# A change to a kernel

A Trainium2 kernel in raw Bass for eight cores. Each change is traced through the code before it is run; then its result is given, and at the end why.

## The inputs

From the reference program:

~~~python
D_MODEL = 1024
BATCH = 4
SEQ = 4096
DEPTH = 1
HGRN_HEADS = 4
HGRN_KEY_DIM = 128
HGRN_VAL_DIM = (D_MODEL // 2) // HGRN_HEADS
HGRN_KEY_WIDTH = HGRN_HEADS * HGRN_KEY_DIM
HGRN_WIDTH = HGRN_HEADS * HGRN_VAL_DIM
CHUNK = 64
POOL_WINDOWS = (2, 4, 8, 16)
POOL_GROUPS = len(POOL_WINDOWS)
POOL_WIDTH = D_MODEL - HGRN_WIDTH
POOL_GROUP_DIM = POOL_WIDTH // POOL_GROUPS
POOL_MAX_W = max(POOL_WINDOWS)
MIX_WIDTH = HGRN_WIDTH + POOL_WIDTH
IN_WIDTH = 2 * HGRN_KEY_WIDTH + 2 * HGRN_WIDTH + POOL_WIDTH
MEM_LEN = 256
XATTN_HEADS = 4
XATTN_HEAD_DIM = D_MODEL // XATTN_HEADS
D_FF = 4 * D_MODEL
EPS = 1e-6
def setup_inputs(seed: int = 0) -> dict:
    key = jax.random.key(seed)
    ks = jax.random.split(key, 24)
    f32 = jnp.float32
    def dense(k, shape, fan_in):
        return jax.random.normal(k, shape, f32) * (fan_in ** -0.5)
    def gain(k, shape):
        return 1.0 + 0.02 * jax.random.normal(k, shape, f32)
    return {
        "x": jax.random.normal(ks[0], (BATCH, SEQ, D_MODEL), f32),
        "mem": jax.random.normal(ks[1], (BATCH, MEM_LEN, D_MODEL), f32),
        "norm_mix_g": gain(ks[2], (DEPTH, D_MODEL)),
        "w_in": dense(ks[3], (DEPTH, D_MODEL, IN_WIDTH), D_MODEL),
        "lb_logits": 0.5 * jax.random.normal(ks[4], (DEPTH + 1, HGRN_KEY_WIDTH), f32),
        "hgrn_norm_g": gain(ks[5], (DEPTH, HGRN_HEADS, HGRN_VAL_DIM)),
        "w_pool": dense(ks[6], (DEPTH, POOL_GROUPS, POOL_GROUP_DIM, POOL_GROUP_DIM), POOL_GROUP_DIM),
        "pool_scale": gain(ks[7], (DEPTH, POOL_WIDTH)),
        "w_out": dense(ks[8], (DEPTH, MIX_WIDTH, D_MODEL), MIX_WIDTH),
        "norm_x_g": gain(ks[9], (DEPTH, D_MODEL)),
        "norm_mem_g": gain(ks[10], (DEPTH, D_MODEL)),
        "w_xq": dense(ks[11], (DEPTH, D_MODEL, XATTN_HEADS, XATTN_HEAD_DIM), D_MODEL),
        "w_xk": dense(ks[12], (DEPTH, D_MODEL, XATTN_HEADS, XATTN_HEAD_DIM), D_MODEL),
        "w_xv": dense(ks[13], (DEPTH, D_MODEL, XATTN_HEADS, XATTN_HEAD_DIM), D_MODEL),
        "w_xo": dense(ks[14], (DEPTH, XATTN_HEADS, XATTN_HEAD_DIM, D_MODEL), D_MODEL),
        "norm_ffn_g": gain(ks[15], (DEPTH, D_MODEL)),
        "w_ff1": dense(ks[16], (DEPTH, D_MODEL, D_FF), D_MODEL),
        "w_ff2": dense(ks[17], (DEPTH, D_FF, D_MODEL), D_FF),
        "final_norm_g": gain(ks[18], (D_MODEL,)),
    }
~~~

## The kernel

This version passes the check below. Parts that the changes do not touch are left out, as marked.

~~~python
import contextlib
import numpy as np
import concourse.bass as bass
import concourse.mybir as mybir
from concourse.bass_utils import run_bass_kernel_spmd
F32 = mybir.dt.float32
BF16 = mybir.dt.bfloat16
AF = mybir.ActivationFunctionType
ALU = mybir.AluOpType
AX = mybir.AxisListType
D = 1024
NTOK = 2048
# ... lines 13 to 15 left out
NORMS = (["P0", "P1", "P2", "P3", "M", "m0", "m1", "m2", "m3"] + [f"X{a}" for a in range(4)]
         + [f"F{a}" for a in range(4)] + [f"Z{a}" for a in range(4)])
NI = {n: i for i, n in enumerate(NORMS)}
SUMMED = ("X1", "X2", "X3", "F0", "F1")
GAIN = {"P": G_MIX, "M": G_MEM, "m": G_MIX, "X": G_X, "F": G_FFN, "Z": G_FIN}
# ... lines 21 to 28 left out
def build_program():
# ... lines 30 to 55 left out
    with es:
        def sb(name, shape, dt):
            return es.enter_context(nc.sbuf_tensor("sb_" + name, list(shape), dt))
        def sem(name):
            return nc.alloc_semaphore(name=name)
# ... lines 61 to 63 left out
        ident = sb("ident", [128, 128], BF16)
# ... lines 65 to 134 left out
        PT = [view(60.5, 8192, BF16, "p (j t) -> p j t", j=8), view(32, 8192, BF16, "p (j t) -> p j t", j=8)]
        pe_f = [view(48 + 4 * i, 4096, F32, "p (h m) -> p h m", h=4) for i in range(2)]
        pn = [view(56 + 2 * i, 2048, BF16, "p (h m) -> p h m", h=4) for i in range(2)]
# ... lines 138 to 157 left out
        psum = es.enter_context(nc.psum_tensor("psum", [128, 8, 512], F32))
        bank = [psum[:, b, :] for b in range(8)]
        bank_bf = [psum[:, b, :].bitcast(BF16) for b in range(8)]
# ... lines 161 to 165 left out
        full = [sem(f"bank_full{b}") for b in range(8)]
# ... lines 167 to 190 left out
        s_nln = sem("norm_ln")
        s_rs = sem("norm_rs")
        s_hT = sem("hT")
        s_th = sem("tanh_f")
        s_ln = sem("log_f")
        s_scan = sem("scan")
        s_ext = sem("extract")
        s_sub = sem("sub")
        s_exs = sem("exp_small")
        s_ed = sem("exp_d")
        s_ec = sem("exp_c")
        s_q = sem("silu_q")
        s_g = sem("silu_g")
        s_qe = sem("qe")
        s_ke = sem("ke")
        s_q2 = sem("q2")
        s_qx = sem("qx")
        s_kx = sem("kx")
        s_kd = sem("kd")
        s_kdT = sem("kdT")
        s_va = sem("v_act")
        s_vd = sem("v_dve")
        s_sT = sem("sT")
        s_stp = sem("state_prefix")
        s_st = sem("state")
        s_sbf = sem("state_bf")
        s_osq = sem("o_sq")
        s_oln = sem("o_ln")
        s_oex = sem("o_rs")
        s_og = sem("o_gate")
        s_mix = sem("mixed")
        s_pb = sem("pbuf")
        s_pw = sem("pool_step")
        s_halo = sem("halo0")
        s_wps = sem("wps")
        s_wfa = sem("w_fold_act")
        s_wfd = sem("w_fold_dve")
        s_res = sem("resid")
        s_kva = sem("kv_act")
        s_kvd = sem("kv_dve")
        s_mx = sem("neg_max")
# ... lines 232 to 238 stand in the diff
            return 16 * m + 8 * (h // 2) + 2 * n + h % 2 + 1
        def hT_n(n, kc=7):
            return 8 * NI[n] + kc + 1
        def res_out(m, dc):
            return 8 * m + dc + 1
        def res_x(a, dc):
            return 32 + 8 * a + dc + 1
        def res_f(c, dc):
            return 64 + 8 * c + dc + 1
        def res_h(half, d2):
            return 64 + 8 * 15 + 4 * half + d2 + 1
        def pool_places():
            at, c = {}, 0
            for m in range(4):
                for g in range(4):
                    c += 1
                    at[m, g, "head"] = c
                for g in range(4):
                    c += g + 1
                    at[m, g, "sum"] = c
                    c += 2 if m == 0 else 1
                    at[m, g, "mean"] = c
                    c += 1
                    at[m, g, "pooled"] = c
                    c += 1
                    at[m, g, "halo"] = c
            return at
        pw = pool_places()
        fills = {}
        n_full = [0] * 8
        emptied = [[] for _ in range(8)]
        place = {}
        def pe_prog(pe):
            ring = {"G": [0, 1, 2], "P": [0, 1, 2, 3, 4, 5], "OB": [3, 4], "ST": [5, 6], "OS": [5, 6, 3, 4],
                    "OUT": [3, 4, 5, 6, 0, 1, 2], "L2": [2], "LO": [5, 6, 3, 4, 2], "L01": [0, 1], "L34": [3, 4], "S": [0, 1, 2, 3],
                    "X": [4, 5, 6], "F0": [0, 1, 2, 3], "F": [0, 1, 2, 3, 4, 5]}
            def take(key, name, *read):
                i = place.get(name, 0)
                place[name] = i + 1
                b = ring[name][i % len(ring[name])]
                for s, n in emptied[b]:
                    pe.wait_ge(s, n)
                emptied[b] = list(read)
                n_full[b] += 1
                fills[key] = (b, n_full[b])
                return b
            def need_hT(n, kc=7):
                pe.wait_ge(s_hT, hT_n(n, kc))
            def sums(n, kc):
# ... lines 288 to 292 left out
                elif n == "P0":
                    pe.wait_ge(s_sq0d if kc % 2 else s_sq0a, kc // 2 + 1)
                elif n == "P1" and kc % 2:
# ... lines 296 to 303 left out
            def proj(key, name, read, w, c0, src):
                b = take(key, name, read)
                for kc in range(8):
                    ins = pe.matmul(bank[b], w[:, kc, c0:c0 + 128], src[:, kc, :], start=(kc == 0), stop=(kc == 7))
                ins.then_inc(full[b], 1)
# ... lines 309 to 314 left out
            def v_proj(T, n, name):
                w = in_w(IN_V)
                b = take(("v", T, n), name, ((s_vd if n % 2 else s_va), 2 * T + n // 2 + 1))
# ... lines 318 to 320 left out
                ins.then_inc(full[b], 1)
# ... lines 322 to 324 left out
            def kd_T(T, p, name):
                b = take(("kdT", T, p), name, (s_kdT, 2 * T + p + 1))
                if T < 4:
                    pe.wait_ge(s_ke, 2 * T + p + 1)
                else:
                    pe.wait_ge(s_kd, 2 * (T - 4) + p + 1)
                for hh in range(2):
                    for n in range(4):
                        lo = 512 * hh + 128 * n
                        ins = pe.transpose(bank_bf[b][:, lo:lo + 128], (kdp[p] if T < 4 else kd)[:, hh, 128 * n:128 * n + 128], ident[:])
                ins.then_inc(full[b], 1)
            def prefix_states(T, p):
                need_v(T)
                pe.wait_ge(s_kdT, 2 * T + p + 1)
                b = take(("pf", T, p), "P", (s_stp, 4 * T + 2 * p + 2))
# ... lines 340 to 344 left out
                ins.then_inc(full[b], 1)
            def f_chunks(T):
                w = in_w(IN_F)
                bb = [take(("f", T, h), "P", (s_th, 4 * T + h + 1)) for h in range(2)]
                for kc in range(8):
                    need_hT(f"P{T}", kc)
                    for h in range(2):
                        ins = pe.matmul(bank[bb[h]], w[:, kc, 128 * h:128 * h + 128], hT[T % 2][:, kc, :], start=(kc == 0),
                                        stop=(kc == 7))
                        if kc == 7:
                            ins.then_inc(full[bb[h]], 1)
# ... lines 356 to 368 left out
            for T in range(1, 4):
# ... lines 370 to 373 left out
                elif T == 3:
# ... lines 375 to 394 left out
            b = take(("halo",), "P", (s_halo, 1))
# ... lines 396 to 399 left out
            ins.then_inc(full[b], 1)
            need_hT("M")
            def kv_proj(nm, w, place0):
                for jp in range(4):
                    if jp % 2 == 0:
                        pe.wait_ge(kv_in[nm][jp // 2], 16)
                    b = take((nm, jp), "P", ((s_kvd if jp % 2 else s_kva), place0 + jp // 2 + 1))
# ... lines 407 to 411 left out
                    ins.then_inc(full[b], 1)
# ... lines 413 to 421 left out
            def fold_attention():
# ... lines 423 to 426 left out
                for i in range(8):
                    h, mc = divmod(i, 2)
                    for half in range(2):
                        b = take(("VO", i, half), "P", ((s_kvd if half else s_kva), 4 + i + 1))
                        for e in range(2):
                            ins = pe.matmul(bank[b], vT[:, 2 * h + e, 128 * mc:128 * mc + 128], xo_w[half][:, 2 * h + e, :],
                                            start=(e == 0), stop=(e == 1))
                        ins.then_inc(full[b], 1)
                for dc in range(8):
                    if dc % 4 == 0:
                        pe.wait_ge(kv_in["xq"][dc // 4], 16)
                    for hp in range(2):
                        b = take(("A", dc, hp), "P", ((s_kvd if hp else s_kva), 12 + dc + 1))
# ... lines 440 to 445 left out
                        ins.then_inc(full[b], 1)
            def p_proj(m):
                w = in_w(IN_P)
                src = hT[m % 2]
                bb = [take(("p", m, g), "G", (s_pb, 4 * m + g + 1)) for g in range(3)]
                for kc in range(8):
                    need_hT(f"m{m}", kc)
                    for g in range(3):
                        ins = pe.matmul(bank[bb[g]], w[:, kc, 128 * g:128 * g + 128], src[:, kc, :], start=(kc == 0),
                                        stop=(kc == 7))
                        if kc == 7:
                            ins.then_inc(full[bb[g]], 1)
                proj(("p", m, 3), "G", (s_pb, 4 * m + 4), w, 384, src)
            def scores(m, h, name):
                b = take(("sc", m, h), name, (s_sT, 4 * m + h + 1))
                pe.wait_ge(s_ke, 2 * (4 + m) + h // 2 + 1)
                pe.wait_ge(s_qe, 4 * m + h + 1)
# ... lines 463 to 468 left out
                ins.then_inc(full[b], 1)
            def updates(m, p):
# ... lines 471 to 473 left out
                for hh in range(2):
                    h = 2 * p + hh
                    b = take(("st", m, h), "ST", (s_st, st_n(m, h, 3)))
# ... lines 477 to 479 left out
                    ins.then_inc(full[b], 1)
            def chain(m, p, name="OB"):
                ob = [take(("ob", m, 2 * p + hh), name, (s_og, 4 * m + 2 * p + hh + 1), (s_osq, 4 * m + 2 * p + hh + 1))
# ... lines 483 to 485 left out
                for n in range(4):
                    lo = 128 * n
                    for hh in range(2):
# ... lines 489 to 494 left out
                        if n == 3:
                            ins.then_inc(full[ob[hh]], 1)
            def o_sums(m, p):
                for hh in range(2):
                    h = 2 * p + hh
                    b = take(("os", m, h), "OS", (s_mix, 4 * m + h + 1))
                    pe.wait_ge(s_osq, 4 * m + h + 1)
                    pe.matmul(bank[b], ones[:], osq[:, hh, :], start=True, stop=True).then_inc(full[b], 1)
            def fold():
# ... lines 504 to 506 left out
                for g in range(4):
                    for half in range(2):
                        b = take(("wf", half, g), "G", ((s_wfd if half else s_wfa), g + 1))
                        pe.matmul(bank[b], wps[:, g, :], wreg[:, OUT0 + half, 4 + g, :], start=True,
                                  stop=True).then_inc(full[b], 1)
            def out_proj(m, dc, name):
                b = take(("out", m, dc), name, (s_res, res_out(m, dc)))
# ... lines 514 to 525 left out
                ins.then_inc(full[b], 1)
            def body(i):
                m = i - 1
                T = 4 + i
                nxt = f"m{i + 1}" if i < 3 else "X0"
# ... lines 531 to 555 left out
                chain(m, 0)
                head("q", 0)
                sums(nxt, 0)
                head("q", 1)
                sums(nxt, 1)
                kd_T(4 + m, 1, "G")
                scores(m, 2, "G")
                scores(m, 3, "G")
                head("q", 2)
                sums(nxt, 2)
                head("q", 3)
                sums(nxt, 3)
                updates(m, 1)
                head("g", 0)
                sums(nxt, 4)
                head("g", 1)
                sums(nxt, 5)
                if i == 1:
                    fold()
                chain(m, 1)
                o_sums(m, 0)
                head("g", 2)
                sums(nxt, 6)
                head("g", 3)
                sums(nxt, 7)
                o_sums(m, 1)
                for n in range(4):
                    v_proj(T, n, "G")
                if i < 3:
                    p_proj(i + 1)
                for dc in range(8):
                    out_proj(m, dc, "OUT")
            p_proj(0)
            for i in range(4):
                body(i)
            def att_scores(a, n, name, pairs=(0, 1)):
                need_hT(f"X{a}")
                pe.wait_ge(a_in, 16)
                k = 4 * a + n
                for hp in pairs:
                    b = take(("S", a, n, hp), name, (s_p, 4 * k + 2 * hp + 2))
                    for kc in range(8):
# ... lines 598 to 614 stand in the diff
                                    stop=(j == 7))
                ins.then_inc(full[b], 1)
            kd_T(7, 0, "L2")
            scores(3, 0, "L01")
            scores(3, 1, "L01")
            updates(3, 0)
            att_scores(0, 0, "L34")
            chain(3, 0, "L01")
            kd_T(7, 1, "L2")
            scores(3, 2, "ST")
# ... lines 625 to 640 stand in the diff
            def ff1(c, fc, name):
                q, a = divmod(c, 4)
                need_hT(f"F{a}")
                u = FFI["1", q, fc // 4]
                pe.wait_ge(ff_in[u], 16)
                proj(("ff1", c, fc), name, (s_relu, 8 * c + fc + 1), ffw[FFW[u][3]], 128 * (fc % 4), hf[a])
            def ff2(c, dc):
                q = c // 4
                u = FFI["2", q, dc // 4]
                pe.wait_ge(ff_in[u], 16)
                w = ffw[FFW[u][3]]
                b = take(("ff2", c, dc), "F", (s_res, res_f(c, dc)))
                for fc in range(8):
                    pe.wait_ge(s_u, 8 * c + fc + 1)
                    ins = pe.matmul(bank[b], w[:, fc, 128 * (dc % 4):128 * (dc % 4) + 128], uT[c % 2][:, fc, :],
                                    start=(fc == 0), stop=(fc == 7))
                ins.then_inc(full[b], 1)
# ... lines 658 to 680 stand in the diff
            for c in range(16):
                if c < 15:
                    for fc in range(8):
                        ff1(c + 1, fc, "F")
                        if c < 2:
                            sums(f"F{c + 2}", fc)
                if c < 15:
                    for dc in range(8):
                        ff2(c, dc)
                        if c > 12 and dc < 4:
                            sums(f"Z{c - 13}", 2 * dc)
                            sums(f"Z{c - 13}", 2 * dc + 1)
            def ff2_half(half, d2):
                b = take(("ff2h", half, d2), "F", (s_res, res_h(half, d2)))
                u = FFI["2", 3, d2 // 2]
                pe.wait_ge(ff_in[u], 16)
                w = ffw[FFW[u][3]]
                for j in range(2):
                    c0 = 128 * ((2 * d2 + j) % 4)
                    for fc in range(8):
                        pe.wait_ge(s_u, 8 * 15 + fc + 1)
                        ins = pe.matmul(bank[b][:, 256 * j:256 * j + 256], w[:, fc, c0:c0 + 128],
                                        uT[1][:, fc, 256 * half:256 * half + 256], start=(fc == 0), stop=(fc == 7))
                ins.then_inc(full[b], 1)
            def sums_half(half, d2):
                if d2 == 0:
                    need_hT(("Z1", "Z2")[half])
                pe.wait_ge(s_sqz, 24 + 4 * half + d2 + 1)
                for j in range(2):
                    ins = pe.matmul(bank[6 + half][:, 0:256], ones[:],
                                    sq[d2 % 2][:, 256 * j:256 * j + 256], start=(d2 == 0 and j == 0),
                                    stop=(d2 == 3 and j == 1))
                ins.then_inc(s_sum, 1)
            for d2 in range(4):
                ff2_half(0, d2)
                for kc in ((0, 1), (2, 3, 4), (5, 6, 7), ())[d2]:
                    sums("Z2", kc)
            for d2 in range(4):
                ff2_half(1, d2)
                sums_half(0, d2)
            for d2 in range(4):
                sums_half(1, d2)
        def act_prog(a):
            def wait_full(key):
                b, n = fills[key]
                a.wait_ge(full[b], n)
                return b
# ... lines 728 to 735 left out
            def tanh_f(T, h):
                if T >= 2:
                    a.wait_ge(s_ke, 2 * (T - 2 if T <= 4 else T - 1) + h // 2 + 1)
                b = wait_full(("f", T, h))
                a.activation(out=th_of(T)[:, h, :], in_=bank[b], func=AF.Tanh, scale=0.5).then_inc(s_th, 1)
            def ln_f(T, p):
                for h in (2 * p, 2 * p + 1):
# ... lines 743 to 746 left out
                    else:
                        a.wait_ge(s_scan, 4 * 4)
                        if T > 4:
                            a.wait_ge(s_qe, 4 * (T - 4) + h - 1)
                    a.activation(out=lb_of(T - 4, p)[:, h % 2, :], in_=th_of(T)[:, h, :], func=AF.Ln, scale=lsc[h],
                                 bias=lbi[h]).then_inc(s_ln, 1)
            def copy_v(T, n):
# ... lines 754 to 756 left out
                elif T:
                    wait_full(("ob", T - 5, 3))
                a.copy(vtok[:, n, :], bank[b]).then_inc(s_va, 1)
            def kdT_copy(T, p):
# ... lines 761 to 764 left out
                a.copy(kdT.rearrange("p h n k -> p (h n k)"), bank_bf[b]).then_inc(s_kdT, 1)
# ... lines 766 to 811 left out
            a.copy(halo[:].rearrange("p g t -> p (g t)"), bank[b][:, 0:64]).then_inc(s_halo, 1)
            def flat(ap, jp):
                return ap[:, 2 * jp:2 * jp + 2, :].rearrange("p j m -> p (j m)")
            for jp in (0, 2):
                b = wait_full(("xk", jp))
                a.copy(flat(kT, jp), bank[b]).then_inc(s_kva, 1)
            kdT_copy(3, 0)
            rs("m0")
            for jp in (0, 2):
                b = wait_full(("xv", jp))
                a.copy(flat(vT, jp), bank[b]).then_inc(s_kva, 1)
# ... lines 823 to 837 left out
            def copy_p(m, gs):
                for g in gs:
# ... lines 840 to 842 left out
                    else:
                        a.wait_ge(s_ke, 8)
                    a.copy(pbuf[g][:, 16:528], bank[b]).then_inc(s_pb, 1)
            def states_bf(m, p, n):
                for hh in range(2):
# ... lines 848 to 850 left out
                    elif m > 0:
# ... lines 852 to 857 left out
                    a.copy(sbf[:, hh, n, :], Sst[:, n % 2, h, :]).then_inc(s_sbf, 1)
            def o_square(m, p):
                for hh in range(2):
# ... lines 861 to 864 left out
                    elif m:
# ... lines 866 to 882 left out
            def silu_q(i, h):
                b = wait_full(("q", i, h))
                if i:
                    a.wait_ge(s_qe, 4 * (i - 1) + h + 1)
# ... lines 887 to 908 left out
            for i in range(1, 4):
                m = i - 1
                T = 4 + i
                nxt = f"m{i + 1}" if i < 3 else "X0"
# ... lines 913 to 930 left out
                for n in range(1, 4):
                    states_bf(m, 1, n)
                silu_g(i, 1)
                if i == 1:
                    for g in range(4):
                        b = wait_full(("wf", 0, g))
                        a.copy(wreg[:, OUT0, 4 + g, :], bank[b]).then_inc(s_wfa, 1)
                o_square(m, 1)
                silu_g(i, 2)
                silu_g(i, 3)
                if i == 3:
                    o_rms(m)
                else:
                    rs(nxt)
                copy_v(T, 0)
                ln_f(T, 0)
                copy_v(T, 2)
                if i == 3:
                    rs(nxt)
                else:
                    o_rms(m)
                if i < 3:
                    copy_p(i + 1, range(3))
                exps(i, 0)
                if i < 3:
                    copy_p(i + 1, (3,))
                ln_f(T, 1)
                exps(i, 1)
            def att_exp(at, n):
                k = 4 * at + n
                r = k % 2
                a.wait_ge(s_mx, k + 1)
                if at == 0 and n == 0:
                    for g in range(4):
                        a.wait_ge(s_pw, pw[3, g, "halo"])
                for h in range(4):
                    b = wait_full(("S", at, n, h // 2))
                    a.activation(out=pe_f[r][:, h, :], in_=bank[b][:, 256 * (h % 2):256 * (h % 2) + 256], func=AF.Exp,
                                 bias=stat[:, r, h:h + 1], accum_out=stat[:, r, 4 + h:5 + h]).then_inc(s_p, 1)
            def att_norm(at, n):
                k = 4 * at + n
# ... lines 972 to 990 stand in the diff
            att_exp(0, 0)
            o_square(3, 0)
            kdT_copy(7, 1)
            states_bf(3, 1, 0)
            att_norm(0, 0)
# ... lines 996 to 1026 stand in the diff
                b = wait_full(("ff1", c, fc))
                if i >= 3:
                    a.wait_ge(s_u, i - 2)
                a.activation(out=rtmp[i % 3], in_=bank[b], func=AF.Relu).then_inc(s_relu, 1)
            def final_squares(at):
                n = f"Z{at}"
                for kc in range(8):
                    a.wait_ge(s_res, res_f(12 + at, kc))
                    a.wait_ge(s_sum, 8 * NI[n] + kc - 1)
                    a.activation(out=sq[kc % 2], in_=xt[:, XSLOT[XT[at]], kc, :], func=AF.Square).then_inc(s_sqz, 1)
            for fc in range(8):
                if fc == 4:
                    rs("F1")
                relu(0, fc)
            for c in range(16):
                if c < 15:
                    for fc in range(8):
                        relu(c + 1, fc)
                if c < 2:
                    rs(f"F{c + 2}")
                if c > 12:
                    final_squares(c - 13)
                    rs(f"Z{c - 13}")
            for half in range(2):
                lo, hi = 256 * half, 256 * half + 256
                for d2 in range(4):
                    a.wait_ge(s_res, res_h(half, d2))
                    a.wait_ge(s_sum, 8 * NI["Z3"] + 4 * half + d2 - 1)
                    a.activation(out=sq[d2 % 2].rearrange("p (k t) -> p k t", k=2),
                                 in_=xt[:, XSLOT[XT[3]], 2 * d2:2 * d2 + 2, lo:hi], func=AF.Square).then_inc(s_sqz, 1)
                acc = bank[6 + half][:, 0:256]
                a.wait_ge(s_sum, 8 * NI["Z3"] + 4 * half + 4)
                a.activation(out=acc, in_=acc, func=AF.Ln, scale=1.0 / D, bias=EPS).then_inc(s_nln, 1)
                a.wait_ge(s_nln, NI["Z3"] + half + 1)
                a.activation(out=acc, in_=acc, func=AF.Exp, scale=-0.5).then_inc(s_rs, 1)
        def dve_prog(v):
            def wait_full(key):
                b, n = fills[key]
                v.wait_ge(full[b], n)
                return b
            def norm(n, src, dst, kcs=range(8)):
                w = 256 if n == "M" else 512
# ... lines 1069 to 1072 left out
            def copy_v(T, n):
# ... lines 1074 to 1076 left out
                elif T:
# ... lines 1078 to 1091 left out
            def scans_prefix(T, p):
                if T:
                    v.wait_ge(s_ke, 2 * (T - 1) + p + 1)
# ... lines 1095 to 1112 left out
            def kd_prefix(T, p):
# ... lines 1114 to 1118 left out
                ins.then_inc(s_ke, 1)
# ... lines 1120 to 1167 left out
            def mask_scores(m, h):
# ... lines 1169 to 1171 left out
                elif m:
# ... lines 1173 to 1180 left out
            def states(m, p):
                v.wait_ge(s_exs, 2 * (4 + m) + p + 1)
                for n in range(4):
                    for h in (2 * p, 2 * p + 1):
# ... lines 1185 to 1188 left out
                        elif m:
# ... lines 1190 to 1196 left out
            def o_gate(m, p):
                for h in (2 * p, 2 * p + 1):
# ... lines 1199 to 1201 left out
                    if h < 2:
                        v.wait_ge(s_ke, 2 * (4 + m) + 2)
# ... lines 1204 to 1219 left out
            def scan(i, h):
                v.wait_ge(s_ln, 4 * (4 + i) + h + 1)
                v.wait_ge(s_ke, 2 * (4 + i) + h // 2)
# ... lines 1223 to 1242 left out
            def mult_qe(i, h):
# ... lines 1244 to 1248 left out
                v.scalar_tensor_tensor(qe[:, h, :], qs[:, h, :], cq[h], lb_of(i, h // 2)[:, h % 2, :], ALU.mult,
                                       ALU.mult).then_inc(s_qe, 1)
            def mult_ke(i, p):
                v.wait_ge(s_ed, 2 * (4 + i) + p + 1)
                v.scalar_tensor_tensor(ke[:, 2 * p:2 * p + 2, :], th[:, 2 * p:2 * p + 2, :], -1.0, Db, ALU.add,
                                       ALU.mult).then_inc(s_ke, 1)
            def mult_kx(i, p):
                v.wait_ge(s_exs, 2 * (4 + i) + p + 1)
                v.wait_ge(s_ke, 2 * (4 + i) + p + 1)
# ... lines 1258 to 1279 left out
            for i in range(1, 4):
                m = i - 1
                T = 4 + i
                nxt = f"m{i + 1}" if i < 3 else "X0"
# ... lines 1284 to 1344 left out
            def att_max(a, n):
                k = 4 * a + n
                b, _ = fills["S", a, n, 0]
                wait_full(("S", a, n, 0))
                wait_full(("S", a, n, 1))
                if k >= 2:
                    v.wait_ge(s_p, 4 * (k - 2) + 4)
                v.tensor_reduce(out=stat[:, k % 2, 0:4],
                                in_=psum[:, b:b + 2, :].rearrange("p b (h m) -> p (b h) m", h=2), axis=AX.X, op=ALU.max,
                                negate=True).then_inc(s_mx, 1)
            def att_rden(a, n):
                k = 4 * a + n
                v.wait_ge(s_p, 4 * k + 4)
                if k >= 2:
                    v.wait_ge(s_pn, 4 * (k - 2) + 4)
                v.reciprocal(stat[:, k % 2, 8:12], stat[:, k % 2, 4:8]).then_inc(s_rd, 1)
            states(3, 0)
            att_max(0, 0)
# ... lines 1363 to 1366 left out
            att_max(0, 1)
# ... lines 1368 to 1372 left out
            att_max(0, 2)
            x = xt[:, MSLOT[3]]
            x1 = xt[:, XSLOT[XT[1]]]
            norm("X1", x1, hq[1], (0, 1))
            resid(("out", 3, 0), x, 0)
            att_rden(0, 2)
            resid(("out", 3, 1), x, 1)
            norm("X1", x1, hq[1], (2, 3))
            resid(("out", 3, 2), x, 2)
            norm("X1", x1, hq[1], (4, 5))
            resid(("out", 3, 3), x, 3)
            norm("X1", x1, hq[1], (6, 7))
            att_max(0, 3)
            resid(("out", 3, 4), x, 4)
            resid(("out", 3, 5), x, 5)
            att_rden(0, 3)
            resid(("out", 3, 6), x, 6)
            resid(("out", 3, 7), x, 7)
            def att_resid(a, dc):
                if a == 3 and dc % 2 == 0:
                    v.wait_ge(x_in[3][dc // 2], 16)
                resid(("X4", a, dc), xt[:, XSLOT[XT[a]]], dc)
            def norm_x(a, kcs):
                if kcs[0] == 0:
                    wait_full(("S", a - 2, 3, 1))
                norm(f"X{a}", xt[:, XSLOT[XT[a]]], hq[a % 2], kcs)
            def norm_f(a, kcs=range(8)):
                norm(f"F{a}", xt[:, XSLOT[XT[a]]], hf[a], kcs)
            def norm_next(a, kcs):
                if a < 2:
                    norm_x(a + 2, kcs)
                else:
                    norm_f(0, kcs)
            for a in range(4):
                if a < 3:
                    att_max(a + 1, 0)
                    att_resid(a, 0)
                    att_rden(a + 1, 0)
                    att_resid(a, 1)
                    norm_next(a, (0, 1, 2, 3))
                    att_max(a + 1, 1)
                    att_resid(a, 2)
                    norm_next(a, (4, 5))
                    att_rden(a + 1, 1)
                    att_resid(a, 3)
                    norm_next(a, (6, 7))
# ... lines 1419 to 1426 stand in the diff
                else:
                    for dc in range(8):
                        if dc == 4:
                            norm_f(1)
                        att_resid(3, dc)
            def final(a, kcs=range(8)):
                x = xt[:, XSLOT[XT[a]]]
                norm(f"Z{a}", x, x, kcs)
            def final_half(half):
                x = xt[:, XSLOT[XT[3]]]
                lo, hi = 256 * half, 256 * half + 256
                v.wait_ge(s_rs, NI["Z3"] + half + 1)
                for kc in range(8):
                    v.scalar_tensor_tensor(x[:, kc, lo:hi], x[:, kc, lo:hi], gcol("Z3", kc), bank[6 + half][:, 0:256], ALU.mult,
                                           ALU.mult).then_inc(s_hT, 1)
            def resid_half(half, d2):
                b = wait_full(("ff2h", half, d2))
                xa = xt[:, XSLOT[XT[3]], 2 * d2:2 * d2 + 2, 256 * half:256 * half + 256]
                v.tensor_tensor(xa, xa, bank[b].rearrange("p (k t) -> p k t", k=2), ALU.add).then_inc(s_res, 1)
            for c in range(16):
                if c < 2:
                    norm_f(c + 2)
                if c < 15:
                    for dc in range(8):
                        resid(("ff2", c, dc), xt[:, XSLOT[XT[c % 4]]], dc)
                        if c > 12 and dc == 4:
                            final(c - 13)
            for d2 in range(4):
                resid_half(0, d2)
            final(2, (0, 1, 2, 3))
            resid_half(1, 0)
            final(2, (4, 5))
            resid_half(1, 1)
            final(2, (6, 7))
            resid_half(1, 2)
            resid_half(1, 3)
            final_half(0)
            final_half(1)
        def pool_prog(p):
            def wait_full(key):
                b, n = fills[key]
                p.wait_ge(full[b], n)
# ... lines 1469 to 1525 left out
            p.dma_start(out=ident[:], in_=cst_d[:, 0:128]).then_inc(cb_in[0], 16)
# ... lines 1527 to 1543 left out
            def windows(m, gs):
# ... lines 1545 to 1547 left out
                if gs[0] == 0:
                    for g in range(4):
                        if m == 0:
                            p.wait_ge(s_halo, 1)
                            p.wait_ge(s_scan, 16)
                            p.wait_ge(s_ke, 8)
# ... lines 1554 to 1577 left out
            def decayed_q(m, pr):
                q = qe[:, 2 * pr:2 * pr + 2, :].rearrange("p h (n j) -> p (h n) j", n=8)
                q4 = qe[:, 2 * pr:2 * pr + 2, :].rearrange("p h (n c j) -> p (h n) c j", n=4, c=2)
                p.wait_ge(s_qe, 4 * m + 2 * pr + 2)
# ... lines 1582 to 1589 left out
            def kd_of(m, pr):
                p.wait_ge(s_ke, 2 * (4 + m) + pr + 1)
# ... lines 1592 to 1597 left out
            def after_resid(a):
                def ready(kc):
                    if a == 3 and kc % 2 == 0:
                        p.wait_ge(x_in[3][kc // 2], 16)
                    elif a < 3:
                        p.wait_ge(s_res, res_out(XT[a], kc))
                return ready
            def after_att(a):
                def ready(kc):
                    p.wait_ge(s_res, res_x(a, kc))
                return ready
            def xa(a):
                return xt[:, XSLOT[XT[a]]]
            for i in range(4):
                if i:
                    kd_of(i - 1, 1)
                    decayed_q(i - 1, 1)
                def next_squares(kcs):
                    if i < 3:
                        squares(f"m{i + 1}", xt[:, MSLOT[i + 1]], loaded(MSLOT[i + 1], (2, 3, 3)[i]), kcs)
                    else:
                        squares("X0", xa(0), after_resid(0), kcs)
                next_squares((0, 1))
                if i == 1:
                    wait_full(("VO", 7, 1))
                    for half in range(2):
                        p.dma_start(out=wreg[:, OUT0 + half], in_=w_out_d[half]).then_inc(wo_in[half], 16)
                windows(i, (0,))
                next_squares((2, 3))
                windows(i, (1,))
                next_squares(range(4, 8))
                windows(i, (2, 3))
                kd_of(i, 0)
                decayed_q(i, 0)
            wait_full(("v", 7, 3))
            load_ff(0)
            kd_of(3, 1)
            decayed_q(3, 1)
            squares_sum("X1", xa(1), after_resid(1))
            squares_sum("X2", xa(2), after_resid(2))
            wait_full(("out", 3, 7))
            load_ff(1)
            load_ff(2)
            squares_sum("X3", xa(3), after_resid(3))
            squares_sum("F0", xa(0), after_att(0))
            squares_sum("F1", xa(1), after_att(1))
            wait_full(("S", 3, 3, 1))
            load_ff(3)
# ... lines 1646 to 1652 stand in the diff
                    i = 8 * c + fc
                    p.wait_ge(s_relu, i + 1)
                    if c >= 2 and fc == 0:
                        wait_full(("ff2", c - 2, 7))
                    r = rtmp[i % 3]
                    p.tensor_tensor(uT[c % 2][:, fc, :], r, r, ALU.mult).then_inc(s_u, 1)
            square_u(0)
            wait_full(("X4", 3, 7))
            for i in (7, 8, 9):
                load_ff(i)
            for c in range(15):
                if c < 2:
                    squares(f"F{c + 2}", xa(c + 2), after_att(c + 2))
                square_u(c + 1)
                if c == 3:
                    wait_full(("ff1", 3, 7))
                    wait_full(("ff2", 3, 7))
                    for i in (10, 11, 12, 13):
                        load_ff(i)
                if c == 7:
                    wait_full(("ff1", 7, 7))
                    for i in (14, 15):
                        load_ff(i)
        def sp_prog(s):
            def wait_full(key):
                b, n = fills[key]
                s.wait_ge(full[b], n)
            def load_x(src, tile, slot):
                for c in range(4):
                    s.dma_start(out=xt[:, slot, 2 * c:2 * c + 2, :], in_=src[tile][:, 2 * c:2 * c + 2, :]).then_inc(x_in[slot][c], 16)
            s.dma_start(out=gains[:], in_=gains_d[:, :]).then_inc(c_in[0], 16)
            s.dma_start(out=lbl[:], in_=lbl_d[:, :]).then_inc(c_in[1], 16)
            load_x(xp_d, 0, 0)
            s.dma_start(out=gno[:], in_=gno_d[:, :]).then_inc(c_in[2], 16)
            s.dma_start(out=psc[:], in_=psc_d[:, :]).then_inc(c_in[3], 16)
            s.dma_start(out=icnt[:].rearrange("p g t -> p (g t)"), in_=icnt_d[:, :]).then_inc(c_in[4], 16)
            s.wait_ge(w_half[IN_F][0], 16)
            load_x(xp_d, 1, 1)
            s.wait_ge(w_half[IN_V][0], 16)
            load_x(xp_d, 2, 2)
            s.wait_ge(s_hT, hT_n("P0"))
            load_x(xp_d, 3, 0)
            s.dma_start(out=memT, in_=mem_d).then_inc(m_in, 16)
            s.wait_ge(s_hT, hT_n("P1"))
            load_x(x_d, 0, MSLOT[0])
            s.wait_ge(s_hT, hT_n("P2"))
            load_x(x_d, 1, MSLOT[1])
            for i in range(8):
                s.wait_ge(s_kva, 4 + 2 * i + 2)
                s.wait_ge(s_kvd, 4 + 2 * i + 2)
                dst = vo_d if i < 4 else a_d
                s.dma_start(out=dst[:, 2048 * (i % 4):2048 * (i % 4) + 2048],
                            in_=stage[i % 2].rearrange("p d c -> p (d c)")).then_inc(st_out[i % 2], 16)
            s.dma_start(out=wst.rearrange("p g c -> p (g c)"), in_=w_pool_d).then_inc(wp_in, 16)
            load_x(x_d, 2, MSLOT[2])
            for c in range(4):
                s.wait_ge(s_res, res_out(0, 2 * c + 1))
                s.dma_start(out=xs_d[:, 2 * c:2 * c + 2, :], in_=xt[:, MSLOT[0], 2 * c:2 * c + 2, :]).then_inc(xs_out[c], 16)
            for c in range(4):
                s.wait_ge(xs_out[c], 16)
                s.dma_start(out=xt[:, MSLOT[3], 2 * c:2 * c + 2, :], in_=x_d[3][:, 2 * c:2 * c + 2, :]).then_inc(x_in[MSLOT[3]][c], 16)
            wait_full(("f", 7, 3))
            s.wait_ge(st_out[0], 64)
            s.wait_ge(st_out[1], 64)
# ... lines 1717 to 1725 stand in the diff
                    s.dma_start(out=y_d[XT[a]][:, 2 * c:2 * c + 2, :],
                                in_=xt[:, XSLOT[XT[a]], 2 * c:2 * c + 2, :]).then_inc(y_out[c], 16)
            for half in range(2):
                lo, hi = 256 * half, 256 * half + 256
                for c in range(2):
                    s.wait_ge(s_hT, 8 * NI["Z3"] + 8 * half + 4 * c + 4)
                    s.dma_start(out=y_d[XT[3]][:, 4 * c:4 * c + 4, lo:hi],
                                in_=xt[:, XSLOT[XT[3]], 4 * c:4 * c + 4, lo:hi]).then_inc(y_out[c], 16)
            for c in range(4):
                s.wait_ge(y_out[c], 80 if c < 2 else 48)
        with nc.Block() as block:
            @block.tensor
            def _(e):
                pe_prog(e)
            @block.scalar
            def _(e):
                act_prog(e)
            @block.vector
            def _(e):
                dve_prog(e)
            @block.gpsimd
            def _(e):
                pool_prog(e)
            @block.sync
            def _(e):
                sp_prog(e)
    return nc
_CACHE = {}
def _constants():
    ident = np.eye(128, dtype=np.float32)
    s = np.arange(128)[:, None]
    t = np.arange(128)[None, :]
    m = (t >= s).astype(np.float32)
    scan = np.ones((128, 512), np.float32)
    scan[:, ::128] = 0.0
    return np.ascontiguousarray(np.concatenate([ident, m, scan], axis=1))
def kernel(x, mem, norm_mix_g, w_in, lb_logits, hgrn_norm_g, w_pool, pool_scale, w_out,
           norm_x_g, norm_mem_g, w_xq, w_xk, w_xv, w_xo, norm_ffn_g, w_ff1, w_ff2, final_norm_g):
    f32 = np.float32
    x = np.asarray(x, f32)
    mem = np.asarray(mem, f32)
# ... lines 1767 to 1796 left out
    for core in range(8):
        b, half = divmod(core, 2)
# ... lines 1799 to 1807 left out
    for core in range(8):
        b, half = divmod(core, 2)
# ... lines 1810 to 1812 left out
~~~

## The check

Each version is built for the chip and then run in the instruction-level simulator with its race detector on. The run must end, and the outputs must be finite and agree with the reference within bounds. A version can fail by a data race, a semaphore race, a deadlock, NaN or inf, wrong values, a read of memory that it has not written, or a refusal by the build. The simulator fills memory that was never written with NaN and refuses most reads of bytes that still belong to an earlier tile.

## Change 1, to the kernel above

~~~diff
--- before.py
+++ after.py
@@ -232,7 +232,7 @@
         s_p = sem("probs")
         s_rd = sem("rden")
         s_pn = sem("probs_n")
-        s_pt = sem("probs_T")
+        s_pt = [sem(f"probs_T{i}") for i in range(4)]
         s_relu = sem("relu")
         s_u = sem("u")
         def st_n(m, h, n):
@@ -598,17 +598,9 @@
                         ins = pe.matmul(bank[b], hq[a % 2][:, kc, 128 * n:128 * n + 128], A1[:, kc, 512 * hp:512 * hp + 512],
                                         start=(kc == 0), stop=(kc == 7))
                     ins.then_inc(full[b], 1)
-            def att_T(a, n, name):
-                k = 4 * a + n
-                b = take(("T", a, n), name, (s_pt, k + 1))
-                for j in range(8):
-                    h, mc = divmod(j, 2)
-                    pe.wait_ge(s_pn, 4 * k + h + 1)
-                    ins = pe.transpose(bank_bf[b][:, 128 * j:128 * j + 128], pn[k % 2][:, h, 128 * mc:128 * mc + 128], ident[:])
-                ins.then_inc(full[b], 1)
             def att_out(a, dc):
                 b = take(("X4", a, dc), "X", (s_res, res_x(a, dc)))
-                pe.wait_ge(s_pt, 4 * a + 4)
+                pe.wait_ge(s_pt[a], 512)
                 pe.wait_ge(vo_in, 16)
                 for j in range(8):
                     ins = pe.matmul(bank[b], VO1[:, j, 128 * dc:128 * dc + 128], PT[a % 2][:, j, :], start=(j == 0),
@@ -625,16 +617,13 @@
             scores(3, 3, "ST")
             att_scores(0, 1, "L34")
             updates(3, 1)
-            att_T(0, 0, "L2")
             chain(3, 1, "L01")
             o_sums(3, 0)
-            att_T(0, 1, "L2")
             o_sums(3, 1)
             sums_one("X1")
             att_scores(0, 2, "L01")
             for dc in range(4):
                 out_proj(3, dc, "LO")
-            att_T(0, 2, "LO")
             att_scores(0, 3, "L01")
             for dc in range(4, 8):
                 out_proj(3, dc, "LO")
@@ -658,23 +647,21 @@
             for a in range(4):
                 nxt = ("X2", "X3", "F0", "F1")[a]
                 if a < 3:
-                    att_scores(a + 1, 0, "S", (0,))
-                    att_T(a, 3, "X")
-                    att_scores(a + 1, 0, "S", (1,))
-                    for piece in ("X0", "X1", "S1", "X2", "T0", "X3", "S2", "X4", "T1", "X5", "S3", "X6", "T2", "X7"):
+                    att_scores(a + 1, 0, "S")
+                    for piece in ("X0", "X1", "S1", "X2", "X3", "S2", "X4", "S3", "X5", "X6", "X7"):
                         k = int(piece[1])
                         if piece[0] == "S":
                             att_scores(a + 1, k, "S")
-                        elif piece[0] == "T":
-                            att_T(a + 1, k, "X")
                         else:
                             att_out(a, k)
                         if piece == "X1":
                             sums_one(nxt)
                 else:
-                    att_T(3, 3, "X")
+                    ff1(0, 0, "F0")
+                    ff1(0, 1, "F0")
                     for k in range(8):
-                        ff1(0, k, "F0")
+                        if k < 6:
+                            ff1(0, k + 2, "F0")
                         att_out(3, k)
                         if k == 1:
                             sums_one(nxt)
@@ -972,19 +959,10 @@
                 r = k % 2
                 a.wait_ge(s_rd, k + 1)
                 if k >= 2:
-                    wait_full(("T", (k - 2) // 4, (k - 2) % 4))
+                    a.wait_ge(s_pt[(k - 2) // 4], 128 * ((k - 2) % 4) + 128)
                 for h in range(4):
                     a.activation(out=pn[r][:, h, :], in_=pe_f[r][:, h, :], func=AF.Copy,
                                  scale=stat[:, r, 8 + h:9 + h]).then_inc(s_pn, 1)
-            def att_T(at, n):
-                b = wait_full(("T", at, n))
-                if at >= 2:
-                    wait_full(("X4", at - 2, 7))
-                else:
-                    a.wait_ge(s_ke, 2 * 7 + 2)
-                    a.wait_ge(s_qe, 16)
-                a.copy(PT[at % 2][:, :, 128 * n:128 * n + 128],
-                       bank_bf[b].rearrange("p (j t) -> p j t", j=8)).then_inc(s_pt, 1)
             kdT_copy(7, 0)
             for n in range(4):
                 states_bf(3, 0, n)
@@ -996,31 +974,24 @@
             att_exp(0, 1)
             for n in range(1, 4):
                 states_bf(3, 1, n)
-            att_T(0, 0)
             o_square(3, 1)
             att_norm(0, 1)
             o_rms(3)
-            att_T(0, 1)
             rs("X1")
             att_exp(0, 2)
             att_norm(0, 2)
-            att_T(0, 2)
             att_exp(0, 3)
             att_norm(0, 3)
             for at in range(4):
-                att_T(at, 3)
                 if at < 3:
                     att_exp(at + 1, 0)
                     att_norm(at + 1, 0)
                     rs(("X2", "X3", "F0")[at])
                     att_exp(at + 1, 1)
-                    att_T(at + 1, 0)
                     att_norm(at + 1, 1)
                     att_exp(at + 1, 2)
-                    att_T(at + 1, 1)
                     att_norm(at + 1, 2)
                     att_exp(at + 1, 3)
-                    att_T(at + 1, 2)
                     att_norm(at + 1, 3)
             def relu(c, fc):
                 i = 8 * c + fc
@@ -1419,8 +1390,8 @@
                     att_max(a + 1, 2)
                     att_resid(a, 4)
                     att_rden(a + 1, 2)
+                    att_max(a + 1, 3)
                     att_resid(a, 5)
-                    att_max(a + 1, 3)
                     att_resid(a, 6)
                     att_rden(a + 1, 3)
                     att_resid(a, 7)
@@ -1646,7 +1617,7 @@
             load_ff(4)
             wait_full(("X4", 2, 7))
             load_ff(5)
-            wait_full(("T", 3, 3))
+            p.wait_ge(s_pt[3], 512)
             load_ff(6)
             def square_u(c):
                 for fc in range(8):
@@ -1717,9 +1688,28 @@
             s.dma_start(out=wreg[:, 0:2].rearrange("p u k c -> p (u k c)"), in_=a_d).then_inc(a_in, 16)
             wait_full(("g", 3, 3))
             s.dma_start(out=wreg[:, 2:4].rearrange("p u k c -> p (u k c)"), in_=vo_d).then_inc(vo_in, 16)
+            def transposes(a, n):
+                k = 4 * a + n
+                if n == 0:
+                    if a >= 2:
+                        wait_full(("X4", a - 2, 7))
+                    else:
+                        s.wait_ge(s_ke, 2 * 7 + 2)
+                        s.wait_ge(s_qe, 16)
+                for j in range(8):
+                    h, mc = divmod(j, 2)
+                    s.wait_ge(s_pn, 4 * k + h + 1)
+                    s.dma_start_transpose(out=PT[a % 2][:, j, 128 * n:128 * n + 128],
+                                          in_=pn[k % 2][:, h, 128 * mc:128 * mc + 128]).then_inc(s_pt[a], 16)
+            for n in range(3):
+                transposes(0, n)
             wait_full(("out", 3, 7))
             for c in range(4):
                 s.dma_start(out=xt[:, 3, 2 * c:2 * c + 2, :], in_=xs_d[:, 2 * c:2 * c + 2, :]).then_inc(x_in[3][c], 16)
+            transposes(0, 3)
+            for a in range(1, 4):
+                for n in range(4):
+                    transposes(a, n)
             for a in range(3):
                 for c in range(4):
                     s.wait_ge(s_hT, hT_n(f"Z{a}", 2 * c + 1))
~~~

### Trace

1. The diff, in order.
   - `s_pt` becomes four semaphores, `probs_T0` to `probs_T3`, one per attention tile.
   - On PE, `att_T` is removed with its `take` of rings L2, LO and X. `att_out` now waits `s_pt[a]` >= 512.
   - The PE piece list loses the T pieces. In the last tile `ff1(0, 0)` and `ff1(0, 1)` move ahead of `att_out(3, 0)`.
   - On ACT, the `att_T` copies are removed. `att_norm` waits `s_pt[(k - 2) // 4]` >= `128 * ((k - 2) % 4) + 128`.
   - On DVE, `att_max(a + 1, 3)` moves ahead of `att_resid(a, 5)`.
   - On Pool, the wait before `load_ff(6)` becomes `s_pt[3]` >= 512.
   - On SP, `transposes(a, n)` issues eight `dma_start_transpose` from `pn[k % 2]` to `PT[a % 2]`, each adding 16 to `s_pt[a]`.

2. Are the new operands legal? Source `pn[k % 2][:, h, 128 * mc:128 * mc + 128]` is BF16, 128 by 128, in SBUF. Destination `PT[a % 2][:, j, 128 * n:128 * n + 128]` is BF16, 128 by 128, in SBUF. The views start at 56, 58, 60.5 and 32 KiB, and the added offsets are multiples of 256 bytes, so 32-byte alignment holds. The Trainium skill's DMA page asks for an HWDGE issuer, a 2-byte dtype, a partition count that is a multiple of 16, and an SBUF destination. SP is an HWDGE issuer, and all four hold.

3. Is the mapping the same? The old transpose put h, mc = divmod(j, 2) at column 128*j of the bank, and the copy moved it to `PT[..][:, j, 128n:128n+128]`. The DMA takes the same block to the same place. Every column of PT for tile a is covered by 4 values of n times 8 values of j. Values agree if ordering holds. Only SP transposes in the printed lines, so no second crossbar stream appears there.

4. Do the totals agree? Tile a has 4 * 8 * 16 = 512. `att_out` waits 512 and Pool waits 512 on `s_pt[3]`. These are full counts: no subset of the increments can reach them, so those waits are sound.

5. Could the new order deadlock? For tile 0, SP runs n = 0, 1, 2, then waits ("out", 3, 7), then n = 3. PE's `out_proj(3, 7)` comes after `att_scores(0, 3)` and does not depend on `s_pt`. `att_norm(0, 3)` has k = 3 and waits `s_pt[0]` >= 256, which the batches before that SP wait supply. `att_norm(1, 0)` has k = 4 and waits 384, again n = 0 to 2. `att_norm(1, 1)` waits 512, which needs transposes(0, 3), whose wait PE reaches before tile 1.

6. Middle: transposes(2, 0) waits ("X4", 0, 7), which PE reaches in the a = 0 pass. `att_norm(2, 2)`, k = 10, waits `s_pt[2]` >= 128, after that. PE order X4, S3, X5 meets DVE order resid 4, max 3, resid 5. No cycle shows.

7. The end: `ff1(0, 4)` in the k = 2 pass needs bank 0 released by relu 0, which ACT reaches after its last `att_norm`. `relu(0, 3)` needs `s_u` >= 1. Pool gives it after `s_pt[3]` reaches 512, which depends on `att_norm(3, 3)`, earlier on ACT. `rs("F1")` comes before relu 4, and PE's `sums_one` for F1 comes after `att_out(3, 1)`, for which `ff1(0, 0)` to `ff1(0, 3)` suffice. No cycle.

8. Now the intermediate waits on `s_pt`. `att_norm(0, 2)`, k = 2, writes `pn[0]`, last read by transposes(0, 0). It waits `s_pt[0]` >= 128. Is that threshold reachable only by the eight DMAs of n = 0? SP issues n = 0 with `s.wait_ge(s_pn, 4 * k + h + 1)`, values 1 to 4, then goes straight to n = 1, waiting 5 to 8. Those come from `att_norm(0, 1)`, k = 1, for which `if k >= 2` is false, so ACT may finish it without any transpose having ended. SP has no wait on `s_pt` between the batches.

9. So up to sixteen DMAs can be in flight on one semaphore, with `pn[0]` and `pn[1]` both being read. The DMA page says completion is not FIFO per issuing engine, and that two in-flight DMAs sharing a semaphore can meet a threshold early. It adds that HWDGE writes the 16 - k unused counts at once, before data lands. Example: seven transposes of n = 0 give 112, and early engine completions of n = 1 fill in for those that the eighth of n = 0 still lacks, total 128, while the eighth of n = 0 is still reading `pn[0]`. ACT then overwrites `pn[0]`.

10. Does another wait order them? Before `att_norm(0, 2)`, ACT waits `s_rd` >= 3 and runs `o_rms(3)`, `rs("X1")` and `att_exp(0, 2)`. None depends on an SP transpose: PE's path to scores and X1 sums has no `s_pt` wait before `att_out(0, 0)`. The delay may be long in practice, but it is no ordering edge.

11. The same at k = 3: threshold 256 with n = 2 possibly issued. Is it? transposes(0, 2) waits `s_pn` >= 9, from `att_norm(0, 2)`, which passed at 128. So n = 1 and n = 2 can overlap. At k = 4, threshold 384 with n = 3 issued; SP's intervening wait on ("out", 3, 7) and its x loads do not wait for n = 2. At k = 5 the wait is 512, the full total, and is sound. Tiles 1 and 2 repeat the pattern. Splitting `s_pt` by tile keeps tiles apart, but not the four batches within a tile.

12. Remaining places. PT reuse for a >= 2 waits ("X4", a - 2, 7), so PE has finished reading. The old T fill also ordered the PT writes and `rtmp` writes behind PE work. The placement of `rtmp` and of older tenants of the PT bytes is in left-out lines, so nothing is concluded there. The moved `att_max(a + 1, 3)` has k >= 2 and keeps its `s_p` wait.

13. Weighing: mapping, legality, totals and progress close. The partial-count waits in `att_norm` do not: 128, 256 and 384 can be met by different sets of DMA increments. The first is at `att_norm(0, 2)`. The resulting overwrite of `pn[0]` would be a data race, but it follows from the ambiguous wait, so the semaphore race is ranked first. The likely escape is a checker that treats SP's transposes as completing in order.

Verdict before the run: it fails with a semaphore race (chance of passing: 14 in 100).

### Result

The version failed with a semaphore race.

~~~text
SemaphoreRace: Activation (I-8760) waits for semaphore $234 probs_T0 >= 128, which can be met by SP (I-12310) (incremented it to 16), SP (I-12312) (incremented it to 32), SP (I-12314) (incremented it to 48), SP (I-12316) (incremented it to 64), SP (I-12318) (incremented it to 80), SP (I-12320) (incremented it to 96), SP (I-12322) (incremented it to 112), SP (I-12324) (incremented it to 128) and also by SP (I-12326) (incremented it to 144), SP (I-12328) (incremented it to 160), SP (I-12330) (incremented it to 176), SP (I-12332) (incremented it to 192), SP (I-12334) (incremented it to 208), SP (I-12336) (incremented it to 224), SP (I-12338) (incremented it to 240), SP (I-12340) (incremented it to 256): on hardware the wait may pass after either.
~~~

## Trying a fix

Steps 8 and 9 hold: the wait of I-8760 for `probs_T0` >= 128 is `att_norm(0, 2)`, I-12310 to I-12324 are batch 0, and I-12326 to I-12340 batch 1. Each batch position needs its own semaphore; `relu` likely needs the lost T order for `rtmp`.

~~~diff
--- before.py
+++ after.py
@@ -601,5 +601,6 @@
             def att_out(a, dc):
                 b = take(("X4", a, dc), "X", (s_res, res_x(a, dc)))
-                pe.wait_ge(s_pt[a], 512)
+                for n in range(4):
+                    pe.wait_ge(s_pt[n], 128 * a + 128)
                 pe.wait_ge(vo_in, 16)
                 for j in range(8):
@@ -960,5 +961,5 @@
                 a.wait_ge(s_rd, k + 1)
                 if k >= 2:
-                    a.wait_ge(s_pt[(k - 2) // 4], 128 * ((k - 2) % 4) + 128)
+                    a.wait_ge(s_pt[(k - 2) % 4], 128 * ((k - 2) // 4) + 128)
                 for h in range(4):
                     a.activation(out=pn[r][:, h, :], in_=pe_f[r][:, h, :], func=AF.Copy,
@@ -1006,4 +1007,6 @@
                     a.wait_ge(s_sum, 8 * NI[n] + kc - 1)
                     a.activation(out=sq[kc % 2], in_=xt[:, XSLOT[XT[at]], kc, :], func=AF.Square).then_inc(s_sqz, 1)
+            for n in range(4):
+                a.wait_ge(s_pt[n], 512)
             for fc in range(8):
                 if fc == 4:
@@ -1618,5 +1621,6 @@
             wait_full(("X4", 2, 7))
             load_ff(5)
-            p.wait_ge(s_pt[3], 512)
+            for n in range(4):
+                p.wait_ge(s_pt[n], 512)
             load_ff(6)
             def square_u(c):
@@ -1701,5 +1705,5 @@
                     s.wait_ge(s_pn, 4 * k + h + 1)
                     s.dma_start_transpose(out=PT[a % 2][:, j, 128 * n:128 * n + 128],
-                                          in_=pn[k % 2][:, h, 128 * mc:128 * mc + 128]).then_inc(s_pt[a], 16)
+                                          in_=pn[k % 2][:, h, 128 * mc:128 * mc + 128]).then_inc(s_pt[n], 16)
             for n in range(3):
                 transposes(0, n)
~~~

`s_pt[n]` gains 128 per tile, 512 in all. Batch k + 4 starts only after `att_norm(k + 4)`, which follows the wait of `att_norm(k + 2)` for batch k, so no later increment can stand in. The waits before `relu` need only transposes that no `ff1` holds up, so they close no cycle. The main risk is a hidden data race on older tenants of the `PT` bytes, whose views are left out. Chance of passing: 77 in 100.

The patched version passed the check.

The run confirms the re-indexed waits; the patched version was not run on a chip. The semaphore race is cured. A semaphore for each batch position is enough but is not the least: two, taken by `k % 2`, would also do, since batch k + 2 starts only after `att_norm(k + 2)` has waited for batch k. The waits before `relu` are no part of that cure and guess at left-out `rtmp` lines, so the printed lines do not show whether they are needed. They newly hold relus 0 to 2, since relu 3 already waits for Pool's `s_u`, and give up their overlap with tile 3's transposes.

## Why change 1 failed

The deciding rule is on the Trainium skill's DMA page: DMAs of one issuer need not complete in order, so a partial count on a semaphore shared by DMAs that are in flight together does not tell which of them are done. A chip could be harmed, since ACT may rewrite `pn[0]` while a transpose still reads it.

Before the change, `wait_full(("T", ...))` protected these lines: PE added one count after the batch's last transpose, so the count named a finished read of `pn`.

The trace in hindsight. The forecast was right, and the deciding steps 8 and 9 hold. Step 1 misreads one move: `ff1(0, 0)` already stood ahead of `att_out(3, 0)`, and it is `ff1(0, 1)` and `ff1(0, 2)` that newly precede it. Step 1 also leaves out that S3 moves ahead of X5, which step 6 uses. Step 9 decided it, after step 8 had shown that nothing on SP separates n = 0 from n = 1. The result settles step 13's doubt whether the checker would treat SP's transposes as completing in order: it did not for this wait.

Step 11 names tiles 1 and 2 only, but k = 14 and k = 15 wait for 128 and 256 on `s_pt[3]` in the same way; the patched version re-indexes those waits too. Step 12's remark on `rtmp` rested on left-out lines, as it said. The patched version ran to its end, but it has other waits, so that run does not by itself show the freedom from deadlock that steps 5 to 7 argue for the failing version.

To carry over. When copies by an engine become DMAs that share one semaphore, check for each wait below the final total whether a later DMA may be issued before the earlier ones have landed; if so, the count does not tell which batch is done.
